# A change to a kernel

A Trainium2 kernel in raw Bass. Each change is traced through the code before it is run; then its result is given, and at the end why.

## The inputs

From the reference program:

~~~python
D_MODEL = 1024
BATCH = 1
SEQ = 512
DEPTH = 1
CHUNK = 64
N_META = 16
Q_BLOCK = 128
EPS = 1e-6
ROPE_THETA = 10000.0
CONV_W = 256
CONV_K = 3
MLA_HEADS = 8
QK_NOPE = 64
QK_ROPE = 32
QK_HEAD = QK_NOPE + QK_ROPE
V_HEAD = 64
MLA_W = MLA_HEADS * V_HEAD
Q_RANK = 256
KV_RANK = 128
RET_HEADS = 4
RET_HEAD = 64
RET_W = RET_HEADS * RET_HEAD
D_MIX = CONV_W + MLA_W + RET_W
IN_SPLITS = (CONV_W, CONV_W, CONV_W, CONV_W, Q_RANK, KV_RANK, QK_ROPE, MLA_W, RET_W, RET_W, RET_W, RET_W)
D_IN = int(np.sum(IN_SPLITS))
IN_OFFSETS = tuple(int(o) for o in np.cumsum(IN_SPLITS)[:-1])
MEM_LEN = 256
GLA_HEADS = 4
GLA_DK = D_MODEL // 8
GLA_DV = D_MODEL // 4
GLA_GATE_RANK = 16
GLA_GATE_TEMP = 16.0
GLA_CHUNK = 64
DSA_HEADS = 8
DSA_KV_HEADS = 2
DSA_HEAD_DIM = 128
IDX_HEADS = 8
IDX_DIM = 64
IDX_TOPK_MAX = 256
MEM_HEADS = 4
MEM_HEAD_DIM = D_MODEL // 4
N_GROUPS = 4
EXPERTS_PER_GROUP = 4
N_EXPERTS = N_GROUPS * EXPERTS_PER_GROUP
EXPERT_TOPK = 2
D_EXPERT = D_MODEL // 4
def setup_inputs(seed=0):
    out = dict(first_inputs(seed))
    for name, value in second_inputs(seed + 1).items():
        if name != "x":
            out[name + "_2"] = value
    return out
def setup_inputs(seed=0):
    import zlib
    import numpy as np
    out = dict(_drawn_inputs(seed))
    spreads = {}
    factors = {'conv_b': 3.946,
     'q_a_norm': 5.877,
     'kv_a_norm': 3.555,
     'q_norm': 8.0,
     'k_norm': 4.273,
     'g_mem_2': 6.32,
     'gla_norm_2': 31.957,
     'dsa_q_norm_2': 28.918,
     'dsa_k_norm_2': 26.239,
     'idx_k_norm_2': 14.692,
     'mem_q_norm_2': 8.0,
     'mem_k_norm_2': 7.805,
     'b_r1_2': 61.921,
     'b_r2_2': 56.877,
     'b_gla_a2_2': 3.387,
     'g_ffn_2': 8.0}
    for name, (base, spread) in spreads.items():
        noise = np.random.default_rng([zlib.crc32(name.encode()), seed]).standard_normal(out[name].shape)
        drawn = base * np.exp(spread * noise) if base else spread * noise
        out[name] = jnp.asarray(drawn.astype(out[name].dtype))
    for name, factor in factors.items():
        out[name] = (out[name] * factor).astype(out[name].dtype)
    return out
~~~

## The kernel

This version passes the check below. Parts that the changes do not touch are left out, as marked.

~~~python
from contextlib import ExitStack
import numpy as np
import concourse.bass as bass
from concourse import mybir
F32 = mybir.dt.float32
F32R = mybir.dt.float32r
ALU = mybir.AluOpType
ACTF = mybir.ActivationFunctionType
X = mybir.AxisListType.X
P = 128
D = 1024
KC = D // P
SEQ = 512
NT = SEQ // P
# ... lines 15 to 17 left out
CHUNK = 64
QKN, QKR, VH = 64, 32, 64
QKH = QKN + QKR
MLA_H = 8
RET_H, RET_D = 4, 64
MEM = 256
GLA_H, GLA_DV = 4, 256
# ... lines 25 to 28 left out
N_EXP = 16
D_EXP = 256
# ... lines 31 to 33 left out
SPLIT_SLOTS = 4
UNIT = 1024
# ... lines 36 to 54 left out
    def done(self, *keys):
        self.count[self.section] += 1
        for key in keys:
            assert key not in self.at, key
            self.at[key] = (self.section, self.count[self.section])
        return self.sems[self.section], 1
    def after(self, *key):
        section, value = self.known.get(key, (self.section, 1)) if not self.ends else self.known[key]
        return self.sems[section], value
    def end_of(self, section):
        return self.sems[section], self.ends.get(section, 1)
def weight_items(w):
    items = {}
    def add(name, src, cols, chunks=KC, per=2):
        n = sum(b - a for a, b in cols)
        units = []
        for k0 in range(0, chunks, per):
            pieces, at = [], 0
            for a, b in cols:
                pieces.append((at, at + b - a, src[P * k0:P * (k0 + per), a:b].rearrange("(k p) n -> p k n", p=P)))
                at += b - a
            units.append((list(range(k0, k0 + per)), n, pieces))
        items[name] = units
# ... lines 78 to 119 left out
    for e in range(N_EXP):
# ... lines 121 to 127 left out
    for e in range(N_EXP):
        for n in range(2):
            add(f"down{e}{n}", w["w_down_2"][0, e], [(512 * n, 512 * n + 512)], chunks=2)
    return items
E_UNITS = 6
E_SLOTS = 12
def make_order():
    order = [("constants",), ("norm", "h")]
# ... lines 136 to 177 left out
    n = NT * MEM_H
    for j in range(n + 3):
        order += [("mem_values", j - 3)] * (j >= 3) + [("mem_turn", j - 2)] * (2 <= j < n + 2) + [("mem_scores", j)] * (j < n)
    order += [("item", n) for n in ("gate20", "w_o20", "gate21", "w_o21")]
# ... lines 182 to 199 stand in the diff
    return ["start"] + [step[1] for step in order if step[0] == "barrier"]
NORMS = {"h": "ln_w", "h2": "g_mix_2", "ffn": "g_ffn_2", "mem": "g_mem_2"}
def program(nc, w, out, known):
    order = make_order()
    items = weight_items(w)
    units, first_unit = [], {}
    for step in order:
# ... lines 207 to 209 left out
    expert_unit = len(units)
    for e in range(N_EXP):
        units += items[f"expert{e}"] + items[f"down{e}0"] + items[f"down{e}1"]
    with ExitStack() as ctx:
        base = 16512
        def sb(name, shape, at_kb, dt=F32):
            assert base + at_kb * 1024 + 4 * int(np.prod(shape[1:])) <= nc.sbuf_usable_end, name
            return nc.alloc_sbuf_tensor_at(name, shape, dt, offset=base + round(at_kb * 32) * 32)
        def semaphore(name):
            return ctx.enter_context(nc.semaphore(name))
        ps = ctx.enter_context(nc.psum_tensor("ps", [P, 8, 512], F32))
# ... lines 221 to 223 left out
        w_lo = sb("w_lo", [P, SPLIT_SLOTS, UNIT], 32, F32R)
# ... lines 225 to 230 left out
        ident = sb("ident", [P, P], 129.25)
# ... lines 232 to 235 left out
        ones = sb("ones", [P, 2], 131.5)
        ss = sb("ss", [P, 8, 72], 131.75)
        sm = sb("sm", [P, 4, 32], 134)
        SC = 134.5
# ... lines 240 to 334 left out
        mqT = sb("mqT", [P, 8, SEQ], SC + 41.5)
        m_prob = sb("m_prob", [P, 3, MEM], SC + 57.5)
        m_probT = sb("m_probT", [P, 2, MEM], SC + 60.5)
        xs_hi = sb("xs_hi", [P, NT, D], SC, F32R)
# ... lines 339 to 348 stand in the diff
        rt = sb("rt", [P, 16, 16], SC + 57.75)
        combine = sb("combine", [P, NT, N_EXP], SC + 58.75)
# ... lines 351 to 360 stand in the diff
        far_hi = sb("far_hi", [P, 2, UNIT], SC + 16, F32R)
        far_lo = sb("far_lo", [P, 2, UNIT], SC + 24, F32R)
        gap_w = sb("gap_w", [P, 2, UNIT], SC + 40, F32R)
# ... lines 364 to 381 left out
        LAST = "unsort"
        sections = sections_of(order)
        PE = Progress(nc, ctx, "tensor", sections, known)
        ACT = Progress(nc, ctx, "scalar", sections, known)
        DVE = Progress(nc, ctx, "vector", sections, known)
        POOL = Progress(nc, ctx, "gpsimd", sections, known)
# ... lines 388 to 393 left out
        def barrier(eng, section):
            before = sections[sections.index(section) - 1]
            for other in (PE, ACT, DVE, POOL):
# ... lines 397 to 410 left out
        def split_slot(g):
            if g < expert_unit:
                return w_hi[:, g % SPLIT_SLOTS, :], w_lo[:, g % SPLIT_SLOTS, :]
            i = (g - expert_unit) % E_SLOTS
            if i < 8:
                hi, lo = (w_hi, w_lo) if i < 4 else (more_hi, more_lo)
                return hi[:, i % 4, :], lo[:, i % 4, :]
            if i < 10:
                return far_hi[:, i - 8, :], far_lo[:, i - 8, :]
            both = gap_w if i == 10 else end_w
            return both[:, 0, :], both[:, 1, :]
        def slot_free(g):
            if g < expert_unit:
                return ("unit", g - SPLIT_SLOTS) if g >= SPLIT_SLOTS else None
            i = g - expert_unit
            if i >= E_SLOTS:
                return "unit", g - E_SLOTS
            return ("unit", expert_unit - 1) if i < 8 else ("resorted", KC - 1)
# ... lines 429 to 513 left out
        def _(sp):
# ... lines 515 to 517 left out
            sp.dma_start(ident[:, :], w["c_ident"]).then_inc(const_in, 16)
# ... lines 519 to 525 left out
            for g, (chunks, n, pieces) in enumerate(units):
                if g >= RAW_SLOTS:
                    sp.wait_ge(*POOL.after("w_lo", g - RAW_SLOTS))
# ... lines 529 to 536 left out
        def _(pool):
            pool.memset(g_rows[:, :], 0.0).then_inc(zeroed, 1)
            pool.memset(ones[:, :], 1.0).then_inc(zeroed, 1)
# ... lines 540 to 552 left out
            def split_low(upto):
                for g in range(fill[0], upto):
# ... lines 555 to 558 left out
                    pool.tensor_tensor(lo[:, 0:a], raw[:, g % RAW_SLOTS, 0:a], hi[:, 0:a].bitcast(F32),
                                       ALU.subtract).then_inc(*POOL.done(("w_lo", g)))
                fill[0] = max(fill[0], upto)
            def mla_norm_keys(t):
# ... lines 563 to 566 left out
                pool.tensor_tensor(x3, x3, ss[0:rows, 4, at:at + 8].unsqueeze(2).to_broadcast([rows, MLA_H, QKH]),
                                   ALU.mult).then_inc(*POOL.done(("hn1", "k", t)))
                pool.wait_ge(*POOL.after("hn1", "k", t))
                pool.tensor_tensor(x3, x3, qk_gain[0:rows, 1, :].unsqueeze(1).to_broadcast([rows, MLA_H, QKH]),
                                   ALU.mult).then_inc(*POOL.done(("hn2", "k", t)))
# ... lines 572 to 590 left out
        def _(pe):
            readers = {b: [] for b in range(8)}
            def claim(bank, *who):
                for engine, key in readers[bank]:
                    pe.wait_ge(*engine.after(*key))
                readers[bank] = list(who)
            def product(dst, l_hi, l_lo, r_hi, r_lo, start, stop, skip=False):
                pe.matmul(dst, l_hi, r_hi, start=start, stop=False, skip_group_check=skip)
                pe.matmul(dst, l_hi, r_lo, start=False, stop=False, skip_group_check=skip)
                return pe.matmul(dst, l_lo, r_hi, start=False, stop=stop, skip_group_check=skip)
            def item(name):
                its = items[name]
                g0 = first_unit[name]
# ... lines 604 to 621 left out
                for u, (chunks, n, _) in enumerate(its):
                    g = g0 + u
                    pe.wait_ge(*POOL.after("w_lo", g))
                    wh = w_hi[:, g % SPLIT_SLOTS, 0:len(chunks) * n].rearrange("p (k n) -> p k n", n=n)
                    wl = w_lo[:, g % SPLIT_SLOTS, 0:len(chunks) * n].rearrange("p (k n) -> p k n", n=n)
                    n_all = n_acc + meta_row
                    for b in range(n_all):
# ... lines 629 to 631 left out
                        for j, k in enumerate(chunks):
                            first = u == 0 and j == 0 and (b == 0 or not small)
                            last = u == last_u and j == len(chunks) - 1
                            if by_feature:
                                cols = slice(P * b, P * b + P)
                                mm = product(ps[:, bank, :], wh[:, j, cols], wl[:, j, cols],
                                             a_hi[:, k, off:off + SEQ], a_lo[:, k, off:off + SEQ], first, last)
                            else:
                                rows = slice(off + P * b, off + P * b + P) if b < NT else slice(0, P)
                                dst = ps[:, bank, n * b:n * b + n] if small else ps[:, bank, 0:n]
                                mm = product(dst, a_hi[:, k, rows], a_lo[:, k, rows], wh[:, j, :], wl[:, j, :],
# ... lines 643 to 648 left out
                    for b in range(meta_blocks):
                        if u == 0 and b == 0:
                            claim(4, *item_readers(name, "meta"))
                        for j, k in enumerate(chunks):
                            at = P * (b + (2 if name == "latent" else 0))
                            cols = slice(at, at + P)
                            mm = product(ps[:, 4, N_META * b:N_META * (b + 1)], wh[:, j, cols], wl[:, j, cols],
# ... lines 656 to 659 left out
            def norm(name):
                tiles = NORM_TILES[name]
                full = [t for t in tiles if t[2] == P]
                for k in range(KC):
                    bank = 4 + k % 4
                    claim(bank, (DVE, ("lo", name, k)))
                    for i, (_, scaled, _) in enumerate(full):
                        pe.wait_ge(*DVE.after("scaled", name, i))
                        tr = pe.transpose(ps[:, bank, P * i:P * i + P], scaled[:, P * k:P * k + P], ident[:, :])
                    tr.then_inc(*PE.done(("T", name, k)))
                if len(full) < len(tiles):
                    claim(3, (DVE, ("meta_t", name)))
                    pe.wait_ge(*DVE.after("scaled", name, len(full)))
                    for k in range(KC):
                        tr = pe.transpose(ps[:, 3, N_META * k:N_META * (k + 1)], tiles[-1][1][:, P * k:P * k + P],
                                          ident[0:N_META, 0:N_META])
                    tr.then_inc(*PE.done(("T", name, "meta")))
            def attention_transposes(tag, h, width, q_bank, k_bank, q_src, k_src):
                claim(q_bank, (ACT, ("qT", tag, h)))
                for t in range(NT):
                    tr = pe.transpose(ps[0:width, q_bank, P * t:P * t + P], q_src(t), ident[:, :])
# ... lines 681 to 684 left out
                for t in range(NT):
                    tr = pe.transpose(ps[0:width, k_bank + 1, P * t:P * t + P], k_src(t), ident[:, :])
# ... lines 687 to 700 left out
            def mla_turn(j):
# ... lines 702 to 706 left out
                for b in range(t + 1):
                    tr = pe.transpose(ps[:, 6, P * b:P * b + P], prob[:, j % 3, N_META + P * b:N_META + P * (b + 1)], ident[:, :])
                tr.then_inc(*PE.done(("PT", "mla", j)))
            def mla_values(j):
# ... lines 711 to 714 left out
                for b in range(t + 1):
                    mm = pe.matmul(ps[:, 7, P:P + VH], probT[:, j % 2, P * b:P * b + P], v_sb[:, b, VH * h:VH * (h + 1)],
                                   start=False, stop=(b == t))
                mm.then_inc(*PE.done(("O", "mla", j)))
# ... lines 719 to 734 left out
            def ret_values(h):
                pe.wait_ge(*DVE.after("sd", h, "meta"))
                claim(0, (ACT, ("rO", h)))
                for t in range(NT):
                    dst = ps[:, 0, RET_D * t:RET_D * (t + 1)]
                    pe.matmul(dst, sd_m[:, P * t:P * t + P], rv[0:N_META, NT, RET_D * h:RET_D * (h + 1)], start=True, stop=False)
                    for b in range(t + 1):
                        pe.wait_ge(*DVE.after("sd", h, b))
                        mm = pe.matmul(dst, sd[:, b, P * t:P * t + P], rv[:, b, RET_D * h:RET_D * (h + 1)],
                                       start=False, stop=(b == t))
                mm.then_inc(*PE.done(("rO", h)))
            def gla_low():
                pe.wait_ge(*ACT.after("sm2"))
                claim(6, (ACT, ("low_t",)))
                for t in range(NT):
                    tr = pe.transpose(ps[0:16, 6, P * t:P * t + P], sm2[:, t, 0:16], ident[:, :])
                tr.then_inc(*PE.done(("low_t",)))
# ... lines 752 to 758 left out
            def gla_states(h):
# ... lines 760 to 766 left out
                for t in range(NT):
                    tr = pe.transpose(ps[:, 6, P * t:P * t + P], g_ke[:, s, P * t:P * t + P], ident[:, :])
                tr.then_inc(*PE.done(("g_keT", h)))
                claim(7, (DVE, ("g_att", h)))
                for t in range(NT):
                    mm = pe.matmul(ps[:, 7, P * t:P * t + P], g_ki[:, s, P * t:P * t + P], g_qd[:, s, P * t:P * t + P],
                                   start=True, stop=True)
                mm.then_inc(*PE.done(("g_att", h)))
                pe.wait_ge(*ACT.after("g_keT", h))
                for pair in ((0, 2), (1, 3), (4, 6), (5,)):
                    bank = state_bank(pair[0])[0]
                    claim(bank, (DVE, ("g_state", h, pair[-1])))
                    for n in pair:
                        rows = slice(CHUNK * (n % 2), CHUNK * (n % 2) + CHUNK)
                        mm = pe.matmul(ps[:, bank, state_bank(n)[1]], g_keT[rows, s, P * (n // 2):P * (n // 2) + P],
                                       gv[rows, n // 2, GLA_DV * h:GLA_DV * (h + 1)], start=True, stop=True)
                    mm.then_inc(*PE.done(("g_upd", h, bank)))
            def gla_values(h):
                s = h % 2
                pe.wait_ge(*DVE.after("g_att", h))
                for t in range(NT):
# ... lines 788 to 795 left out
                    for half in range(2):
# ... lines 797 to 801 left out
                        mm = pe.matmul(ps[rows, bank, 0:GLA_DV], g_qd[:, s, CHUNK * n:CHUNK * (n + 1)], state[:, n, :],
                                       start=False, stop=True)
                    mm.then_inc(*PE.done(("g_o", h, t)))
            def mix(tag):
                for c in range(KC):
                    bank = 4 + c % 4
                    claim(bank, (DVE, ("mix_lo", tag, c)))
                    for t in range(NT):
                        pe.wait_ge(*MIX_NEEDS(tag, c, t))
                        src = go if tag == "gla" else merged
                        tr = pe.transpose(ps[:, bank, P * t:P * t + P], src[:, t, P * c:P * c + P], ident[:, :])
                    tr.then_inc(*PE.done(("mixT", tag, c)))
            def idx_key():
                claim(6, (ACT, ("ikT",)))
                for t in range(NT):
                    pe.wait_ge(*DVE.after("ik2", t))
                    tr = pe.transpose(ps[:, 6, P * t:P * t + P], ik2[:, t, :], ident[:, :])
                tr.then_inc(*PE.done(("ikT",)))
# ... lines 820 to 829 left out
            def head_transposes(tag, c, src, last_needed):
                bank = 4 + c % 4
                claim(bank, (ACT, (tag, c)))
                for t in range(len(src)):
                    pe.wait_ge(*DVE.after(*last_needed[t]))
                    tr = pe.transpose(ps[:, bank, P * t:P * t + P], src[t], ident[:, :])
                tr.then_inc(*PE.done((tag, c)))
# ... lines 837 to 846 left out
            def dsa_scores(j):
                h, t = divmod(j, NT)
# ... lines 849 to 852 left out
            def dsa_turn(j):
# ... lines 854 to 856 left out
                for b in range(j % NT + 1):
                    tr = pe.transpose(ps[:, bank, P * b:P * b + P], d_prob[:, j % 3, P * b:P * b + P], ident[:, :])
                tr.then_inc(*PE.done(("d_PT", j)))
            def dsa_values(j):
                h, t = divmod(j, NT)
# ... lines 862 to 866 left out
                for b in range(t + 1):
                    mm = pe.matmul(ps[:, bank, P * t:P * t + P], dv[:, b, P * g:P * g + P], d_probT[:, j % 2, P * b:P * b + P],
                                   start=(b == 0), stop=(b == t))
                mm.then_inc(*PE.done(("d_O", j)))
# ... lines 871 to 879 left out
            def mem_scores(j):
                h, t = divmod(j, NT)
                claim(4 + j % 2, (ACT, ("m_exp", j)))
                for c in range(2):
                    mm = pe.matmul(ps[:, 4 + j % 2, 0:MEM], mqT[:, 2 * h + c, P * t:P * t + P], mkT[:, 2 * h + c, :],
                                   start=(c == 0), stop=(c == 1))
                mm.then_inc(*PE.done(("m_S", j)))
            def mem_turn(j):
                pe.wait_ge(*DVE.after("m_norm", j))
                claim(6, (ACT, ("m_PT", j)))
                for b in range(2):
                    tr = pe.transpose(ps[:, 6, P * b:P * b + P], m_prob[:, j % 3, P * b:P * b + P], ident[:, :])
                tr.then_inc(*PE.done(("m_PT", j)))
            def mem_values(j):
                h, t = divmod(j, NT)
                pe.wait_ge(*ACT.after("m_PT", j))
                for c in range(2):
# ... lines 897 to 899 left out
                    for b in range(2):
                        mm = pe.matmul(ps[:, bank, P * t:P * t + P], mv[:, b, 2 * P * h + P * c:2 * P * h + P * (c + 1)],
                                       m_probT[:, j % 2, P * b:P * b + P], start=(b == 0), stop=(b == 1))
                mm.then_inc(*PE.done(("m_O", j)))
            def sort():
                pe.wait_ge(*DVE.after("hot"))
                pe.wait_ge(*POOL.after("all_ones"))
                pe.wait_ge(sort_in, 32)
                claim(6, (DVE, ("counts",)))
                pe.matmul(ps[:, 6, 0:16], before_t[:, :], rt[:, 3, :], start=True, stop=True, skip_group_check=True)
                pe.matmul(ps[:, 6, 16:32], all_ones[:, :], rt[:, 3, :], start=True, stop=True,
# ... lines 911 to 914 left out
                claim(7, (DVE, ("combine_s",)))
                for s in range(NT):
                    for t in range(NT):
                        mm = pe.matmul(ps[:, 7, N_EXP * s:N_EXP * (s + 1)], perm[:, t, P * s:P * s + P].bitcast(F32),
                                       combine[:, t, :], start=(t == 0), stop=(t == NT - 1), skip_group_check=True)
                mm.then_inc(*PE.done(("combine_s",)))
            def resort():
                for t in range(NT):
                    pe.wait_ge(*POOL.after("xs_lo", t))
                for k in range(KC):
                    bank = k % 4
                    claim(bank, (DVE, ("s_lo", k)))
                    for t in range(NT):
                        for i, x in enumerate((xs_hi, xs_lo)):
                            mm = pe.matmul(ps[:, bank, :], x[:, t, P * k:P * k + P], perm[:, t, :], start=(t + i == 0),
                                           stop=(t == NT - 1 and i == 1))
# ... lines 931 to 943 stand in the diff
                    for k in range(KC):
# ... lines 945 to 981 stand in the diff
                    claim(bank, (ACT, ("permT", s)))
                    for t in range(NT):
                        tr = pe.transpose(ps[:, bank, P * t:P * t + P], perm[:, t, P * s:P * s + P].bitcast(F32), ident[:, :])
                    tr.then_inc(*PE.done(("permT", s)))
                for t in range(NT):
                    for n in range(2):
                        bank = (2 + 2 * t + n) % 8
                        claim(bank, (DVE, ("x", LAST, t)))
                        for s in range(NT):
# ... lines 991 to 994 left out
                            mm = pe.matmul(ps[:, bank, :], p, y_lo[:, s, 512 * n:512 * n + 512], start=False, stop=(s == NT - 1))
                        mm.then_inc(*PE.done(("unsorted", t, n)))
            def latent_sums():
# ... lines 998 to 1000 left out
                for t in range(NT):
                    for c in range(2):
                        pe.matmul(ps[:, 6, t:t + 1], cq_sq[:, c, P * t:P * t + P], ones[:, 0:1], start=(c == 0), stop=(c == 1))
                for t in range(NT):
                    pe.matmul(ps[:, 6, NT + t:NT + t + 1], ckv_sq[:, N_META + P * t:N_META + P * (t + 1)], ones[:, 0:1],
                              start=True, stop=True)
                pe.matmul(ps[0:N_META, 6, 8:9], ckv_sq[:, 0:N_META], ones[:, 0:1], start=True,
                          stop=True).then_inc(*PE.done(("lat_ss",)))
            def mix_one():
                for c in range(6):
                    bank = 6 + c % 2
                    claim(bank, (DVE, ("mix_lo", 2 + c)))
                    for t in range(NT):
# ... lines 1014 to 1018 left out
                        tr = pe.transpose(ps[:, bank, P * t:P * t + P], src, ident[:, :])
                    tr.then_inc(*PE.done(("mixT", 2 + c)))
            active = []
            pe.wait_ge(const_in, 80)
            for step, *a in order:
                if step == "constants":
                    pe.wait_ge(gains_in, 16 * n_gain_dmas)
                    claim(7, (DVE, ("gains",)))
                    pe.transpose(ps[:, 7, 0:64], g_rows[:, :], ident[0:64, 0:64]).then_inc(*PE.done(("gains",)))
# ... lines 1028 to 1077 left out
                elif step == "mem_values":
                    mem_values(*a)
                elif step == "sort":
                    sort()
                elif step == "resort":
                    resort()
# ... lines 1084 to 1095 stand in the diff
                    barrier(pe, a[0])
                    PE.section = a[0]
        @block.scalar
        def _(act):
            fill = [0]
            def split_high(upto):
                for g in range(fill[0], upto):
# ... lines 1103 to 1107 left out
                    nc.scalar.activation(split_slot(g)[0][:, 0:a], raw[:, g % RAW_SLOTS, 0:a], ACTF.Copy).then_inc(*ACT.done(("w_hi", g)))
# ... lines 1109 to 1139 left out
            def item(name):
# ... lines 1141 to 1150 left out
                elif name == "conv_b":
                    for b in range(2):
                        act.wait_ge(*PE.after("acc", name, 2 + b))
                        nc.scalar.activation(cz[:, b, :], ps[:, 2 + b, :], ACTF.Silu).then_inc(*ACT.done(("cz", b)))
# ... lines 1155 to 1190 left out
                elif name == "mla_z":
                    for t in range(NT):
                        act.wait_ge(*PE.after("acc", name, t))
                        nc.scalar.activation(z_mla[:, t, :], ps[:, t, :], ACTF.Silu).then_inc(*ACT.done(("z_mla", t)))
                elif name == "ret_vz":
                    for t in range(NT + 1):
# ... lines 1197 to 1199 left out
                        if t < NT:
                            nc.scalar.activation(z_ret[:, t, :], ps[:, t, 256:512], ACTF.Silu).then_inc(*ACT.done(("z_ret", t)))
# ... lines 1202 to 1210 left out
                elif name.startswith(("gla_v", "gla_g")):
                    n = int(name[-1])
                    for t in range(NT):
# ... lines 1214 to 1217 left out
                        else:
                            if n or t >= 2:
                                act.wait_ge(*DVE.after("go", *divmod(NT * n + t - 2, NT), 1))
                            nc.scalar.activation(g_silu[:, t % 2, :], ps[:, t, :], ACTF.Silu).then_inc(*ACT.done(("g_silu", n, t)))
# ... lines 1222 to 1258 left out
                        dst = (mk if n < 2 else mv)[:, t, 512 * (n % 2):512 * (n % 2) + 512]
                        nc.scalar.activation(dst, ps[:, t, :], ACTF.Copy).then_inc(*ACT.done(("mkv", n, t)))
            def resort():
                for k in range(KC):
# ... lines 1263 to 1282 stand in the diff
                    nc.scalar.activation(permT[:, s, :], ps[:, s % 2, :], ACTF.Copy).then_inc(*ACT.done(("permT", s)))
                for s in range(NT):
                    act.wait_ge(*DVE.after("y", NT * (N_EXP - 1) + s))
                    nc.scalar.activation(y_hi[:, s, :], y_exp[:, s, :], ACTF.Copy).then_inc(*ACT.done(("y_hi", s)))
# ... lines 1287 to 1314 left out
            def gla_values(h):
                for t in range(NT):
# ... lines 1317 to 1319 left out
                    if h or t:
                        act.wait_ge(*ACT.after("g_oss", *divmod(NT * h + t - 1, NT)))
# ... lines 1322 to 1400 left out
            def mem_values(j):
                h, t = divmod(j, NT)
# ... lines 1403 to 1406 left out
            def route():
# ... lines 1408 to 1411 left out
            def loads(section):
# ... lines 1413 to 1420 left out
                elif section == "experts":
                    act.dma_start(r_bias[:, 0:4], w["b_r1_2"][0].partition_broadcast(P)).then_inc(route_in, 16)
                    act.dma_start(r_bias[:, 4:20], w["b_r2_2"][0].partition_broadcast(P)).then_inc(route_in, 16)
                    act.dma_start(iota[:, :], w["c_iota"].partition_broadcast(P)).then_inc(sort_in, 16)
                    act.dma_start(before_t[:, :], w["c_before"]).then_inc(sort_in, 16)
# ... lines 1426 to 1474 left out
            steps = {"mla_sums": mla_sums, "mla_scores": mla_scores, "mla_turn": mla_turn, "ret_values": ret_values,
                     "ret_norm": ret_norm, "mix_one": mix_one, "gla_low": gla_low, "gla_decays": gla_decays,
                     "gla_states": gla_states, "gla_values": gla_values, "mix": mix, "idx_key": idx_key,
# ... lines 1478 to 1484 stand in the diff
                    if b:
                        act.wait_ge(*DVE.after("gate_sum", b - 1, n, NT - 1))
                    else:
# ... lines 1488 to 1490 left out
                if step == "item":
                    split_high(min(expert_unit, first_unit[a[0]] + len(items[a[0]]) + 2))
# ... lines 1493 to 1501 left out
                elif step == "weights":
                    split_high(min(len(units), expert_unit + a[0]))
# ... lines 1504 to 1516 left out
                elif step in steps:
                    steps[step](*a)
# ... lines 1519 to 1523 left out
        def _(dve):
# ... lines 1525 to 1534 left out
            def norm(name):
# ... lines 1536 to 1547 left out
                for k in range(KC):
                    dve.wait_ge(*ACT.after("hi", name, k))
                    dve.scalar_tensor_tensor(lo[:, k, off:off + n], ps[:, 4 + k % 4, 0:n], col(NORMS[name], k),
                                             hi[:, k, off:off + n].bitcast(F32), ALU.mult,
                                             ALU.subtract).then_inc(*DVE.done(("lo", name, k)))
                if name == "h":
# ... lines 1554 to 1558 left out
                    dve.tensor_tensor(act_lo[:, :, 0:N_META], meta_t[:, :, :], act_hi[:, :, 0:N_META].bitcast(F32),
                                      ALU.subtract).then_inc(*DVE.done(("meta_lo", name)))
            def low_part(key, lo, src, hi, gain=1.0):
                return dve.scalar_tensor_tensor(lo, src, gain, hi.bitcast(F32), ALU.mult,
                                                ALU.subtract).then_inc(*DVE.done(key))
            turned = []
            def rope_turn(key, x, out, rows, heads, half, t, cos, sin):
# ... lines 1566 to 1578 left out
                dve.tensor_tensor(out[:, :, 0:half], tmp[0], tmp[1], ALU.subtract).then_inc(*DVE.done((*key, 4)))
# ... lines 1580 to 1683 left out
            def gla_decays(h):
# ... lines 1685 to 1692 left out
                dve.scalar_tensor_tensor(gz[:, :], gz[:, :], 0.0, gex[:, :], ALU.min, ALU.subtract).then_inc(*DVE.done(("g_la0", h)))
# ... lines 1694 to 1840 left out
            def mem_values(j):
# ... lines 1842 to 1847 left out
            def route():
                step_at = [0]
                def link(ins, *name):
                    step_at[0] += 1
                    ins.then_inc(*DVE.done(("route", step_at[0]), *name))
                    dve.wait_ge(*DVE.after("route", step_at[0]))
# ... lines 1854 to 1868 left out
                dve.tensor_tensor(four(2), g, one(0), ALU.subtract).then_inc(*DVE.done(("r_g",)))
# ... lines 1870 to 1877 left out
                dve.tensor_tensor(rt[:, 9, 0:4], rt[:, 10, 0:4], rt[:, 5, 0:4], ALU.subtract).then_inc(*DVE.done(("r_d",)))
# ... lines 1879 to 1889 left out
            def sort():
                step_at = [0]
                def link(ins):
                    step_at[0] += 1
                    ins.then_inc(*DVE.done(("sort", step_at[0])))
                    dve.wait_ge(*DVE.after("sort", step_at[0]))
# ... lines 1896 to 1904 left out
                link(dve.tensor_tensor(so[:, 3, :], so[:, 2, :], so[:, 1, :], ALU.subtract))
# ... lines 1906 to 1911 left out
                for t in range(NT):
                    dve.tensor_scalar(perm[:, t, :], iota[:, :], so[:, 5, t:t + 1], None,
                                      ALU.is_equal).then_inc(*DVE.done(("perm", t)))
                link(dve.tensor_tensor(by_group(6), by_group(2)[:, :, NT - 1:NT].to_broadcast([P, 4, NT]),
                                       iota[:, 0:SEQ:P].unsqueeze(1).to_broadcast([P, 4, NT]), ALU.is_gt))
                link(dve.tensor_tensor(by_group(7), by_group(3)[:, :, 0:1].to_broadcast([P, 4, NT]),
                                       iota[:, P - 1:SEQ:P].unsqueeze(1).to_broadcast([P, 4, NT]), ALU.is_le))
                link(dve.tensor_tensor(so[:, 6, :], so[:, 6, :], so[:, 7, :], ALU.mult))
                dve.tensor_copy(flags[:, :], so[:, 6, :]).then_inc(*DVE.done(("flags",)))
                dve.wait_ge(*PE.after("combine_s"))
                dve.tensor_copy(combine_s[:, :, :], ps[:, 7, 0:NT * N_EXP].rearrange("p (t n) -> p t n", n=N_EXP)
                                ).then_inc(*DVE.done(("combine_s",)))
                dve.wait_ge(*DVE.after("combine_s"))
            def resort():
                for k in range(KC):
                    dve.wait_ge(*ACT.after("s_hi", k))
                    low_part(("s_lo", k), mix_lo[:, k, :], ps[:, k % 4, :], mix_hi[:, k, :], col("g_ffn_2", k))
                for t in range(NT):
# ... lines 1930 to 1966 stand in the diff
                    dve.tensor_tensor(y_lo[:, s, :], y_exp[:, s, :], y_hi[:, s, :].bitcast(F32),
                                      ALU.subtract).then_inc(*DVE.done(("y_lo", s)))
                for t in range(NT):
                    for n in range(2):
# ... lines 1971 to 2024 left out
            def mla_norm(t):
                rows = P if t < NT else N_META
                for kind, x in (("q", q_sb), ("k", k_sb)):
# ... lines 2028 to 2037 left out
                    else:
                        dve.wait_ge(*POOL.after("hn2", "k", t))
# ... lines 2040 to 2059 left out
            def mla_values(j):
                h, t = divmod(j, NT)
# ... lines 2062 to 2094 left out
                             1.0 if c < 4 else col("ret_norm"))
            steps = {"item": item, "norm": norm, "conv": conv, "latent_sums": latent_sums, "mla_sums": mla_sums,
                     "mla_norm": mla_norm, "mla_scores": mla_scores, "mla_turn": mla_turn, "mla_values": mla_values,
                     "ret_scores": ret_scores, "ret_norm": ret_norm, "mix_one": mix_one, "gla_decays": gla_decays,
# ... lines 2099 to 2105 stand in the diff
                if step == "constants":
                    dve.wait_ge(*PE.after("gains"))
                    dve.tensor_copy(gains[:, :], ps[:, 7, 0:64]).then_inc(*DVE.done(("gains",)))
                    dve.wait_ge(*DVE.after("gains"))
# ... lines 2110 to 2123 left out
                elif step in steps:
                    steps[step](*a)
# ... lines 2126 to 2128 left out
        for engine, p in (("tensor", PE), ("scalar", ACT), ("vector", DVE), ("gpsimd", POOL)):
            known[engine] = p.at
            known[engine + " ends"] = p.count
def constants():
# ... lines 2133 to 2152 left out
    mm = np.arange(N_META)[:, None]
    decay_m = np.stack([np.exp(g * (c + N_META - mm)) for g in log_g]) * RET_D ** -0.5
# ... lines 2155 to 2185 left out
~~~

## The check

Each version is built for the chip and then run in the instruction-level simulator with its race detector on. The run must end, and the outputs must be finite and agree with the reference within bounds. A version can fail by a data race, a semaphore race, a deadlock, NaN or inf, wrong values, a read of memory that it has not written, or a refusal by the build. The simulator fills memory that was never written with NaN and refuses most reads of bytes that still belong to an earlier tile.

## Change 1, to the kernel above

~~~diff
--- before.py
+++ after.py
@@ -182,18 +182,13 @@
     order += [("mix", "merged"), ("item", "w_out20"), ("item", "w_out21")]
     order += [("barrier", "experts"), ("norm", "ffn"), ("split_x",), ("item", "router"), ("weights", 4), ("route",)]
     order += [("sort",), ("resort",), ("weights", E_UNITS)]
-    n = NT * N_EXP
-    for v in range(n + 3):
-        if v < n:
-            order += [("up", v)]
-        if v >= 3:
-            order += [("down", v - 3)]
-        if 2 <= v < n + 2:
-            order += [("turn", v - 2)]
-        if v >= 3:
-            order += [("add", v - 3)]
-        if v < n and v % NT:
+    for v in range(NT * N_EXP):
+        if v >= NT and v // NT % 4 == 0:
+            order += [("finish", v - NT)]
+        order += [("visit", v)]
+        if v % NT:
             order += [("weights", E_UNITS * (v // NT + 1) + 2 * (v % NT))]
+    order += [("finish", NT * (N_EXP - 1) + s) for s in range(NT)]
     order += [("unsort",)]
     return order
 def sections_of(order):
@@ -339,10 +334,8 @@
         xs_lo = sb("xs_lo", [P, NT, D], SC + 16, F32R)
         y_exp = sb("y_exp", [P, NT, D], SC)
         perm = sb("perm", [P, NT, SEQ], SC + 32, F32R)
-        hid = sb("hid", [P, 3, D_EXP], SC + 48)
-        e_silu = sb("e_silu", [P, 2, D_EXP], SC + 51)
-        hid_hi = sb("hid_hi", [P, 2, D_EXP], SC + 53, F32R)
-        hid_lo = sb("hid_lo", [P, 2, D_EXP], SC + 55, F32R)
+        hid_hi = sb("hid_hi", [P, NT, D_EXP], SC + 48, F32R)
+        hid_lo = sb("hid_lo", [P, NT, D_EXP], SC + 52, F32R)
         rl = sb("rl", [P, NT, 20], SC + 57)
         r_bias = sb("r_bias", [P, 20], SC + 57.5)
         rank = sb("rank", [P, 4], SC + 57.625)
@@ -351,10 +344,12 @@
         combine_s = sb("combine_s", [P, NT, N_EXP], SC + 59)
         so = sb("so", [P, 8, 16], SC + 59.25)
         flags = sb("flags", [P, 16], SC + 59.75, mybir.dt.int32)
-        skipped = sb("skipped", [1, 3, NT * N_EXP], SC + 72)
-        iota = sb("iota", [P, SEQ], SC + 60)
-        before_t = sb("before_t", [P, P], SC + 62)
-        all_ones = sb("all_ones", [P, P], SC + 62.5)
+        hid = sb("hid", [P, 2, D_EXP], SC + 60)
+        e_silu = sb("e_silu", [P, 2, D_EXP], SC + 62)
+        skipped = sb("skipped", [1, 2, NT * N_EXP], SC + 72)
+        iota = sb("iota", [P, SEQ], SC + 48)
+        before_t = sb("before_t", [P, P], SC + 50)
+        all_ones = sb("all_ones", [P, P], SC + 50.5)
         permT = sb("permT", [P, NT, SEQ], 48, F32R)
         more_hi = sb("more_hi", [P, 4, UNIT], 48, F32R)
         more_lo = sb("more_lo", [P, 4, UNIT], 64, F32R)
@@ -931,13 +926,28 @@
                     mm.then_inc(*PE.done(("resorted", k)))
             def flag(v):
                 return active[NT * (v // NT // 4) + v % NT] != 0
-            def skip(done):
-                pe.matmul(ps[0:1, 3, 0:1], ones[:, 0:1], ones[:, 0:1], start=True, stop=True).then_inc(*done)
-            def up(v):
+            def skip(done, steps):
+                pe.matmul(ps[0:1, 3, 0:1], ones[:, 0:1], ones[:, 0:1], start=True, stop=True).then_inc(done[0], steps)
+            def down(v):
+                e, s = divmod(v, NT)
+                g0 = expert_unit + E_UNITS * e + 4
+                b0 = 4 + 2 * (v % 2)
+                pe.wait_ge(*POOL.after("w_lo", g0 + 1))
+                pe.wait_ge(*DVE.after("hid_lo", v))
+                claim(b0, (DVE, ("y", v)))
+                claim(b0 + 1, (DVE, ("y", v)))
+                for n in range(2):
+                    wh, wl = split_slot(g0 + n)
+                    for c in range(2):
+                        mm = product(ps[:, b0 + n, :], hid_hi[:, s, P * c:P * c + P], hid_lo[:, s, P * c:P * c + P],
+                                     wh[:, 512 * c:512 * c + 512], wl[:, 512 * c:512 * c + 512], c == 0, c == 1)
+                done = PE.done(("down", v), *([("unit", g0 + i) for i in range(2)] if s == NT - 1 else []))
+                mm.then_inc(*done)
+                return done
+            def visit(v):
                 e, s = divmod(v, NT)
                 g0 = expert_unit + E_UNITS * e
                 bank = v % 2
-                done = PE.done(("up", v), *([("unit", g0 + i) for i in range(4)] if s == NT - 1 else []))
                 with pe.If(flag(v)):
                     pe.wait_ge(*POOL.after("w_lo", g0 + 3))
                     claim(bank, (ACT, ("e_silu", v)), (DVE, ("hid", v)))
@@ -945,37 +955,22 @@
                         wh, wl = [x[:, 512 * (k % 2):512 * (k % 2) + 512] for x in split_slot(g0 + k // 2)]
                         rows = slice(P * s, P * s + P)
                         mm = product(ps[:, bank, :], mix_hi[:, k, rows], mix_lo[:, k, rows], wh, wl, k == 0, k == KC - 1)
-                    mm.then_inc(*done)
-                with pe.Else():
-                    skip(done)
-            def turn(v):
-                done = PE.done(("turn", v))
-                with pe.If(flag(v)):
+                    mm.then_inc(*PE.done(("up", v), *([("unit", g0 + i) for i in range(4)] if s == NT - 1 else [])))
+                    if e % 4:
+                        down(v - NT)
                     pe.wait_ge(*DVE.after("hid", v))
                     claim(2, (ACT, ("hid_hi", v)), (DVE, ("hid_lo", v)))
                     for c in range(2):
-                        tr = pe.transpose(ps[:, 2, P * c:P * c + P], hid[:, v % 3, P * c:P * c + P], ident[:, :])
+                        tr = pe.transpose(ps[:, 2, P * c:P * c + P], hid[:, v % 2, P * c:P * c + P], ident[:, :])
+                    done = PE.done(("turn", v))
                     tr.then_inc(*done)
                 with pe.Else():
-                    skip(done)
-            def down(v):
-                e, s = divmod(v, NT)
-                g0 = expert_unit + E_UNITS * e + 4
-                b0 = 4 + 2 * (v % 2)
-                done = PE.done(("down", v), *([("unit", g0 + i) for i in range(2)] if s == NT - 1 else []))
+                    skip(done, 3 if e % 4 else 2)
+            def finish(v):
                 with pe.If(flag(v)):
-                    pe.wait_ge(*POOL.after("w_lo", g0 + 1))
-                    pe.wait_ge(*DVE.after("hid_lo", v))
-                    claim(b0, (DVE, ("y", v)))
-                    claim(b0 + 1, (DVE, ("y", v)))
-                    for n in range(2):
-                        wh, wl = split_slot(g0 + n)
-                        for c in range(2):
-                            mm = product(ps[:, b0 + n, :], hid_hi[:, v % 2, P * c:P * c + P], hid_lo[:, v % 2, P * c:P * c + P],
-                                         wh[:, 512 * c:512 * c + 512], wl[:, 512 * c:512 * c + 512], c == 0, c == 1)
-                    mm.then_inc(*done)
+                    done = down(v)
                 with pe.Else():
-                    skip(done)
+                    skip(done, 1)
             def unsort():
                 for s in range(NT):
                     bank = s % 2
@@ -1084,12 +1079,10 @@
                     pe.wait_ge(*DVE.after("flags"))
                     active = [pe.value_load(flags[0:1, i:i + 1], min_val=0, max_val=1) for i in range(16)]
                     pe.wait_ge(*DVE.after("s_lo", KC - 1))
-                elif step == "up":
-                    up(*a)
-                elif step == "turn":
-                    turn(*a)
-                elif step == "down":
-                    down(*a)
+                elif step == "visit":
+                    visit(*a)
+                elif step == "finish":
+                    finish(*a)
                 elif step == "unsort":
                     unsort()
                 elif step == "barrier":
@@ -1263,20 +1256,17 @@
                     act.wait_ge(*PE.after("resorted", k))
                     nc.scalar.activation(mix_hi[:, k, :], ps[:, k % 4, :], ACTF.Copy,
                                          scale=col("g_ffn_2", k)).then_inc(*ACT.done(("s_hi", k)))
-            def up(v):
+            def visit(v):
                 act.wait_ge(*PE.after("up", v))
                 if v >= 2:
                     act.wait_ge(*ACT.after("e_silu", v - 2))
                     act.wait_ge(*DVE.after("hid", v - 2))
-                done = ACT.done(("e_silu", v))
-                nc.scalar.activation(e_silu[:, v % 2, :], ps[:, v % 2, 0:D_EXP], ACTF.Silu).then_inc(*done)
-            def turn(v):
+                nc.scalar.activation(e_silu[:, v % 2, :], ps[:, v % 2, 0:D_EXP], ACTF.Silu).then_inc(*ACT.done(("e_silu", v)))
                 act.wait_ge(*PE.after("turn", v))
-                if v >= 2:
-                    act.wait_ge(*ACT.after("hid_hi", v - 2))
-                    act.wait_ge(*PE.after("down", v - 2))
-                done = ACT.done(("hid_hi", v))
-                nc.scalar.activation(hid_hi[:, v % 2, :], ps[:, 2, 0:D_EXP], ACTF.Copy).then_inc(*done)
+                if v >= NT:
+                    act.wait_ge(*ACT.after("hid_hi", v - NT))
+                    act.wait_ge(*PE.after("down", v - NT))
+                nc.scalar.activation(hid_hi[:, v % NT, :], ps[:, 2, 0:D_EXP], ACTF.Copy).then_inc(*ACT.done(("hid_hi", v)))
             def unsort():
                 for s in range(NT):
                     act.wait_ge(*PE.after("permT", s))
@@ -1478,7 +1468,7 @@
                      "idx_scores": idx_scores, "dsa_prepare": dsa_prepare, "dsa_scores": dsa_scores,
                      "dsa_turn": dsa_turn, "dsa_values": dsa_values, "mem_prepare": mem_prepare,
                      "mem_scores": mem_scores, "mem_turn": mem_turn, "mem_values": mem_values, "route": route,
-                     "up": up, "turn": turn, "unsort": unsort}
+                     "visit": visit, "unsort": unsort}
             for step, *a in order:
                 if step == "item" and a[0].startswith("gate"):
                     b, n = int(a[0][4]), int(a[0][5])
@@ -1930,37 +1920,39 @@
                     dve.memset(y_exp[:, t, :], 0.0).then_inc(*DVE.done(("y", t - NT)))
             def flag(v):
                 return active[NT * (v // NT // 4) + v % NT] != 0
-            def skip(i, v, done):
-                dve.tensor_scalar(skipped[0:1, i, v:v + 1], ones[0:1, 0:1], 1.0, None, ALU.mult).then_inc(*done)
-            def up(v):
-                done = DVE.done(("hid", v))
+            def skip(i, v, done, steps):
+                dve.tensor_scalar(skipped[0:1, i, v:v + 1], ones[0:1, 0:1], 1.0, None, ALU.mult).then_inc(done[0], steps)
+            def add(v):
+                e, s = divmod(v, NT)
+                dve.wait_ge(*PE.after("down", v))
+                dve.wait_ge(*DVE.after("y", v - NT))
+                for n in range(2):
+                    y = y_exp[:, s, 512 * n:512 * n + 512]
+                    op = dve.scalar_tensor_tensor(y, ps[:, 4 + 2 * (v % 2) + n, :], combine_s[:, s, e:e + 1], y, ALU.mult, ALU.add)
+                done = DVE.done(("y", v))
+                op.then_inc(*done)
+                return done
+            def visit(v):
+                e, s = divmod(v, NT)
                 with dve.If(flag(v)):
                     dve.wait_ge(*ACT.after("e_silu", v))
-                    if v >= 3:
-                        dve.wait_ge(*PE.after("turn", v - 3))
-                    dve.tensor_tensor(hid[:, v % 3, :], ps[:, v % 2, D_EXP:2 * D_EXP], e_silu[:, v % 2, :], ALU.mult).then_inc(*done)
+                    if v >= 2:
+                        dve.wait_ge(*PE.after("turn", v - 2))
+                    dve.tensor_tensor(hid[:, v % 2, :], ps[:, v % 2, D_EXP:2 * D_EXP], e_silu[:, v % 2, :],
+                                      ALU.mult).then_inc(*DVE.done(("hid", v)))
+                    dve.wait_ge(*ACT.after("hid_hi", v))
+                    done = DVE.done(("hid_lo", v))
+                    dve.scalar_tensor_tensor(hid_lo[:, s, :], ps[:, 2, 0:D_EXP], 1.0, hid_hi[:, s, :].bitcast(F32),
+                                             ALU.mult, ALU.subtract).then_inc(*done)
+                    if e % 4:
+                        done = add(v - NT)
                 with dve.Else():
-                    skip(0, v, done)
-            def turn(v):
-                done = DVE.done(("hid_lo", v))
+                    skip(0, v, done, 3 if e % 4 else 2)
+            def finish(v):
                 with dve.If(flag(v)):
-                    dve.wait_ge(*ACT.after("hid_hi", v))
-                    dve.scalar_tensor_tensor(hid_lo[:, v % 2, :], ps[:, 2, 0:D_EXP], 1.0,
-                                             hid_hi[:, v % 2, :].bitcast(F32), ALU.mult, ALU.subtract).then_inc(*done)
+                    done = add(v)
                 with dve.Else():
-                    skip(1, v, done)
-            def add(v):
-                e, s = divmod(v, NT)
-                done = DVE.done(("y", v))
-                with dve.If(flag(v)):
-                    dve.wait_ge(*PE.after("down", v))
-                    dve.wait_ge(*DVE.after("y", v - NT))
-                    for n in range(2):
-                        y = y_exp[:, s, 512 * n:512 * n + 512]
-                        op = dve.scalar_tensor_tensor(y, ps[:, 4 + 2 * (v % 2) + n, :], combine_s[:, s, e:e + 1], y, ALU.mult, ALU.add)
-                    op.then_inc(*done)
-                with dve.Else():
-                    skip(2, v, done)
+                    skip(1, v, done, 1)
             def unsort():
                 for s in range(NT):
                     dve.wait_ge(*ACT.after("y_hi", s))
@@ -2099,7 +2091,7 @@
                      "gla_states": gla_states, "gla_rstd": gla_rstd, "mix": mix, "idx_key": idx_key,
                      "idx_scores": idx_scores, "dsa_prepare": dsa_prepare, "dsa_scores": dsa_scores,
                      "dsa_values": dsa_values, "mem_prepare": mem_prepare, "mem_scores": mem_scores,
-                     "mem_values": mem_values, "route": route, "sort": sort, "up": up, "turn": turn, "add": add,
+                     "mem_values": mem_values, "route": route, "sort": sort, "visit": visit, "finish": finish,
                      "unsort": unsort}
             active = []
             for step, *a in order:
~~~

### Trace

1. The hunks, in order.
- `make_order`: steps up/turn/down/add become `visit(v)`, plus `finish(v-4)` for e = 4, 8, 12 and finish 60..63 at the end.
- Buffers: hid_hi goes to [P,4,256] at SC+48..52 and hid_lo to SC+52..56. hid has 2 slots at SC+60..62, e_silu is at SC+62..64, skipped has 2 rows. iota is at SC+48..50, before_t at 50..50.5, all_ones at 50.5..51.
- PE: `skip(done, steps)`, `down` called inside `visit`, `finish`. Banks are v%2, 2, 4..7, and 3 for skips.
- Dispatch renames on PE.
- ACT: up and turn merge; the waits become v-NT.
- ACT step table.
- DVE: `visit`, `add`, `finish`, `skip` by steps.
- DVE step table.

2. Are all keys made once? With 64 visits, e%4 != 0 calls `down(v - NT)`: experts 0,1,2 of each group. `finish` at e = 4, 8, 12 covers experts 3, 7, 11, and the tail covers 15. Each v gets one "down" on PE and one "y" on DVE. `visit(60..63)` does down 56..59, then finish 60..63. Complete, no key twice.

3. Do skipped counts match? PE taken: up, down (if e%4), turn, so 3 or 2. `skip(done, 3 if e % 4 else 2)` matches. DVE: hid, hid_lo, y, so 3 or 2; matches. Finish is 1 on both. ACT has no branch. Is the flag of v right for down(v-4)? `flag` indexes NT*(v//NT//4)+v%NT; with e%4 != 0 both lie in one group with the same s, so it is the same register. The finish of expert 3 uses its own v, hence group 0.

4. An increment of 3 or 2 on a matmul and a tensor_scalar: is it legal? The Trainium skill gives 1 as the compute increment beside 16 for DMA; it describes no refusal of another amount. A wait for N+1 is met when N goes to N+3. Earlier increments come from the same engine, whose MATMULs complete in program order (PE) or whose queue is strict FIFO (DVE), so the sum stands for all before it. Whether the builder takes the amount stays a small doubt.

5. Run v=0, active. PE: claim(0), 8 products, up0. ACT: e_silu0. DVE: hid0 into slot 0. PE waits hid0, claim(2), two transposes, turn0. ACT: hid_hi0. DVE: hid_lo0. The loop closes.
v=5 (e=1,s=1): PE claim(1) waits e_silu3 and hid3. `down(1)` waits hid_lo1, done in DVE visit 1; banks 6,7 have pre-expert readers. Then hid5, turn5. ACT waits down1, already issued ahead of turn5. DVE hid_lo5, then add(1).
v=7: down(3) claims 6,7 and waits y1, which DVE produces in visit 5 after hid_lo5. PE has issued turn5 by then. No cycle.
v=16 (e=4): finish(12) waits hid_lo12, from visit 12. Claim waits y10, produced in visit 14. DVE finish(12) waits down12. Then visit 16.
Tail: finish(62) claims 4,5, waits y60, which DVE adds after down60. It ends.

6. Could weights deadlock, since down units are freed later? After visit(4e+3), weights reach 6(e+2), so offsets 4,5 of expert e+1 need the same offsets of expert e-1. Those keys sit on down(4(e-1)+3), which PE issues inside visit 4e+3, or in the finish before it, ahead of the turn that ACT's visit waits on. For e=1, units 16,17 need 4,5, freed at down(3) in visit 7. The loads fit 12 slots. Offsets 0..3 need up(4(e-1)+3), earlier still. Units 8..11 wait on resorted. Closed.

7. Overwrites of hid_hi[:, s]. ACT at v waits `PE.after("down", v - NT)`. Down itself waits hid_lo(v-4), the DVE reader of hid_hi. hid_lo[:, s] is written by DVE after ACT hid_hi(v), which already had down(v-4). When v begins a skipped group and v-4 was active, finish(v-4) still performs that chain. When v-4 was skipped, the cumulative count implies the older downs.

8. hid[v%2]: DVE waits turn(v-2), the PE reader of that slot. e_silu[v%2]: ACT waits hid(v-2). PSUM 0/1: claim waits for both readers of v-2. `readers` is filled at build time, so a skipped visit still leaves ACT's and DVE's keys, and ACT's unconditional reads at a skipped visit are covered at the next claim.

9. Bank 2 when v is active and v+1 skipped: PE jumps to turn(v+1) without waiting for hid_lo(v), so ACT's hid_hi(v+1) read of bank 2 may meet DVE's hid_lo(v) read. On silicon two engines reading one bank × quadrant collide. Was that pair ordered before the change? Old `turn` in the else branch also waited for nothing, and ACT `turn(v+1)` waited for hid(v+1) at most through up(v+3); DVE issues hid(v+1) before hid_lo(v). The pair was therefore unordered in the checked version too: the change does not create it. It is a read with a read, with no data altered.

10. Overlays. DVE's last iota reads precede `flags`; PE waits `DVE.after("flags")` before any visit, and before_t and all_ones are read by PE in `sort`. ACT's hid_hi(0) waits turn0, after all of these, skipped or not. hid at SC+60 and e_silu at SC+62..64 no longer share with them. m_prob and mqT belong to the section before the barrier, which iota's old place (in m_prob and m_probT) also needed.
Does something in the experts section use SC+48..51 before `sort`, such as the ffn norm's scaled tiles, or SC+63..64? Those allocations are left out; printed neighbours are gap_w 40..48, rl at 57, so_/flags to 60.

11. Tail: y_hi(0) follows y60 only, but ACT first waits all permT keys, issued on PE after finish(63). Whatever y_hi overlays, the last hid_hi reads are over. Bank claims in `unsort` wait on the y and e_silu readers left by the last visits. skipped rows 0 and 1 exist, indices below 64, inside [1,2,64].

12. Weighing. No certain fault appears. The riskiest new access is ACT's write of hid_hi[:, s] while down(v-4) or hid_lo(v-4) may still read it; `act.wait_ge(*PE.after("down", v - NT))` closes it. Remaining doubts: the multi-step increment, and iota's new bytes against unprinted buffers. The version is expected to pass.

Verdict before the run: it passes the check (chance of passing: 77 in 100).

### Result

The version failed with a data race.

~~~text
PsumBankConflict: PSUM bank conflict (core 0): DVE READ(ps) and the earlier Activation READ(ps) both use PSUM bank 2, partitions 0-31, and nothing orders them: the earlier instruction is Activation instruction #795 and engine DVE is only synchronized with Activation instructions through #791.
Prior Instruction I-13897 : ACT Activation wait:S[tensor_done_experts]>=28 out=[dt.float32r@hid_hi_164_set+512:[[1024, 128], [1, 256]]] in=[dt.float32@ps_set+1024:[[4096, 128], [1, 256]], 0, 1, 0] func=ActivationFunctionType.Copy  update:S[scalar_done_experts]++1
Current Instruction I-17216 : DVE TensorScalarPtr wait:S[scalar_done_experts]>=38 out=[dt.float32r@hid_lo_165_set+256:[[1024, 128], [1, 256]]] in=[dt.float32@ps_set+1024:[[4096, 128], [1, 256]], 1, dt.float32@hid_hi_164_set+256:[[1024, 128], [1, 256]]] op0=AluOpType.mult reverse0=False op1=AluOpType.subtract reverse1=False apply_transpose=False is_tensor_scalar_addr=False is_scalar_tensor_tensor=True is_tensor_tensor_scan=False negate_second_output=False  update:S[vector_done_experts]++1
~~~

## Trying a fix

Step 9: on bank 2, offset 512 of `hid_hi` is ACT's slot s=2 read, offset 256 of `hid_lo` DVE's s=1 read. DVE knows ACT through #791, while #795 awaits only PE (`tensor_done_experts` 28). ACT must wait for the preceding `hid_lo`, also across skips.

~~~diff
--- before.py
+++ after.py
@@ -1264,4 +1264,6 @@
                 nc.scalar.activation(e_silu[:, v % 2, :], ps[:, v % 2, 0:D_EXP], ACTF.Silu).then_inc(*ACT.done(("e_silu", v)))
                 act.wait_ge(*PE.after("turn", v))
+                if v:
+                    act.wait_ge(*DVE.after("hid_lo", v - 1))
                 if v >= NT:
                     act.wait_ge(*ACT.after("hid_hi", v - NT))
~~~

ACT's bank 2 read of visit v now follows DVE's read of v - 1; a skipped visit's increment preserves the count. DVE's `hid_lo` of v - 1 needs only `hid_hi` of v - 1 and work of earlier visits, so no cycle appears. Banks 0 and 1 already have the wait on `hid` of v - 2, and banks 4 to 7 have one reader engine. A hidden fault in later visits or left-out overlays remains the main risk. Chance of passing: 86 in 100.

The patched version passed the check.

The pass confirms that ordering ACT's copy behind the previous `hid_lo` removes the conflict; it was not run on a chip. That is a cure. "#795 awaits only PE" fits its own wait field, but its visit also ran `act.wait_ge(*DVE.after("hid", v - 2))`, which is too old to help. A wait in PE's else branch, before `skip`, for `hid_lo` of v - 1 is another place. A call of `claim(2, ...)` there would not do: `readers` is filled at build time, so after the taken branch's call it would wait for `hid_hi` and `hid_lo` of v, and ACT's `hid_hi` of v waits for the `turn` of v that `skip` has yet to signal, a deadlock.

## Why change 1 failed

The Trainium skill's PSUM page bars ScalarE and VectorE from one bank and quadrant together, two reads included: the collision raises an error and readers mostly get wrong data. Before the change, PE's `down` of v waited for `hid_lo` of v ahead of `turn` of v+1, so ACT inherited that order. A chip would be harmed whenever the two reads overlap; the chip case is not run.

The trace in hindsight. Step 9 found the exact pair, then dismissed it. It said "The pair was therefore unordered in the checked version too", having looked only at the else branch of `turn` on PE and at ACT's wait for `hid`. The old PE order, printed in the first hunk, was `up(v)`, `down(v - 3)`, `turn(v - 2)`, so `down` of v came before `turn` of v+1. With v active, that `down` ran `pe.wait_ge(*DVE.after("hid_lo", v))`, and ACT's wait for `turn` of v+1 inherited it, even through the skip.

In the new order `down` of v comes four visits later, in `visit(v + NT)` or in `finish(v)`, too late for that turn. In a taken visit `claim(2, ...)` still carries the wait, and `skip` leaves it out. The patched version puts the order on ACT, which has no branch.

Step 9's "It is a read with a read, with no data altered" misjudges the harm: two reads of one bank and quadrant collide too, and the readers mostly get wrong data. That the kernel above passed with the race detector on was itself a reason to look for the order that held the pair there.

Step 12 then left the pair out, writing "No certain fault appears". The skip amounts in step 3 hold on recounting.

To carry over. When pipeline steps are merged under a runtime branch, list the waits each removed step passed on through a cumulative semaphore, and check the skipped branch for an engine that still reads the PSUM bank. Two reads from ScalarE and VectorE on one bank and quadrant count as a conflict when nothing orders them.
